# A change to a kernel

A Trainium2 kernel in raw Bass. Each change is traced through the code before it is run; then its result is given, and at the end why.

## The inputs

From the reference program:

~~~python
D_MODEL = 2048
BATCH = 1
SEQ = 256
DEPTH = 1
N_MEM = 256
MEM_HEADS = 4
MEM_HD = 256
BRANCH_WIDTH = 1024
MEM_WIDTH = MEM_HEADS * MEM_HD
HG_HEADS = 8
HG_DK = 128
HG_DV = 128
HG_WIDTH = HG_HEADS * HG_DK
HG_CHUNK = 64
MLA_HEADS = 8
MLA_Q_RANK = 512
MLA_KV_RANK = 512
MLA_NOPE = 128
MLA_ROPE = 64
MLA_V = 128
MLA_QK = MLA_NOPE + MLA_ROPE
MLA_WIDTH = MLA_HEADS * MLA_V
ROPE_THETA = 10000.0
Q_BLOCK = 128
N_BRANCH = 3
D_FF = -(-8 * D_MODEL // (3 * 256)) * 256
ALPHA = (2.0 * DEPTH) ** 0.25
BETA = (8.0 * DEPTH) ** -0.25
LN_EPS = 1e-5
RMS_EPS = 1e-6
IN_SPLITS = (HG_WIDTH, HG_WIDTH, HG_WIDTH, HG_WIDTH, HG_WIDTH,
             MLA_Q_RANK, MLA_KV_RANK, MLA_ROPE, MEM_WIDTH, N_BRANCH * D_MODEL)
IN_WIDTH = sum(IN_SPLITS)
kernel_name = "hybrid_hgrn2_mla_memory_deepnorm_encoder"
_drawn_inputs = setup_inputs
def setup_inputs(seed: int = 0) -> dict:
    key = jax.random.key(seed)
    ks = jax.random.split(key, 24)
    f32 = jnp.float32
    L = DEPTH
    def nrm(k, shape, scale):
        return jax.random.normal(k, shape, f32) * scale
    def gain(k, shape):
        return 1.0 + 0.02 * jax.random.normal(k, shape, f32)
    return {
        "x": nrm(ks[0], (BATCH, SEQ, D_MODEL), 1.0),
        "mem": nrm(ks[1], (BATCH, N_MEM, D_MODEL), 1.0),
        "positions": jnp.tile(jnp.arange(SEQ, dtype=jnp.int32)[None, :], (BATCH, 1)),
        "ln_emb_g": gain(ks[2], (D_MODEL,)),
        "ln_emb_b": nrm(ks[3], (D_MODEL,), 0.02),
        "hgrn_lb_logits": nrm(ks[4], (2, DEPTH + 1, HG_WIDTH), 0.5),
        "w_in": nrm(ks[5], (L, D_MODEL, IN_WIDTH), D_MODEL ** -0.5),
        "hgrn_norm_g": gain(ks[6], (L, HG_DV)),
        "mla_g_cq": gain(ks[7], (L, MLA_Q_RANK)),
        "mla_g_ckv": gain(ks[8], (L, MLA_KV_RANK)),
        "mla_w_uq": nrm(ks[9], (L, MLA_Q_RANK, MLA_HEADS * MLA_QK), MLA_Q_RANK ** -0.5),
        "mla_w_ukv": nrm(ks[10], (L, MLA_KV_RANK, MLA_HEADS * (MLA_NOPE + MLA_V)), MLA_KV_RANK ** -0.5),
        "mem_w_kv": nrm(ks[11], (L, D_MODEL, 2 * MEM_WIDTH), D_MODEL ** -0.5),
        "w_branch": nrm(ks[12], (L, N_BRANCH, BRANCH_WIDTH, D_MODEL), BETA * BRANCH_WIDTH ** -0.5),
        "w_o": nrm(ks[13], (L, D_MODEL, D_MODEL), BETA * D_MODEL ** -0.5),
        "ln1_g": gain(ks[14], (L, D_MODEL)),
        "ln1_b": nrm(ks[15], (L, D_MODEL), 0.02),
        "w_ffn_gate": nrm(ks[16], (L, D_MODEL, D_FF), D_MODEL ** -0.5),
        "w_ffn_up": nrm(ks[17], (L, D_MODEL, D_FF), D_MODEL ** -0.5),
        "w_ffn_down": nrm(ks[18], (L, D_FF, D_MODEL), BETA * D_FF ** -0.5),
        "ln2_g": gain(ks[19], (L, D_MODEL)),
        "ln2_b": nrm(ks[20], (L, D_MODEL), 0.02),
    }
def setup_inputs(seed=0):
    import zlib
    import numpy as np
    out = dict(_drawn_inputs(seed))
    spreads = {}
    factors = {'mem': 3.369,
     'ln_emb_b': 2.709,
     'hgrn_lb_logits': 8.0,
     'hgrn_norm_g': 177.424,
     'mla_g_cq': 8.0,
     'mla_g_ckv': 8.0,
     'mla_w_uq': 3.732,
     'mla_w_ukv': 3.011,
     'mem_w_kv': 3.171,
     'ln1_g': 2.673,
     'ln2_g': 24.731,
     'ln2_b': 24.382,
     'ln1_b': 6.073}
    for name, (base, spread) in spreads.items():
        noise = np.random.default_rng([zlib.crc32(name.encode()), seed]).standard_normal(out[name].shape)
        drawn = base * np.exp(spread * noise) if base else spread * noise
        out[name] = __import__('jax').numpy.asarray(drawn.astype(out[name].dtype))
    for name, factor in factors.items():
        out[name] = (out[name] * factor).astype(out[name].dtype)
    return out
~~~

## The kernel

This version passes the check below. Parts that the changes do not touch are left out, as marked.

~~~python
from contextlib import ExitStack
import numpy as np
import concourse.bass as bass
from concourse import mybir
F32 = mybir.dt.float32
F32R = mybir.dt.float32r
I32 = mybir.dt.int32
ALU = mybir.AluOpType
ACT = mybir.ActivationFunctionType
P = 128
D = 2048
T = 256
TT = T // P
KD = D // P
BW = 1024
NB = BW // P
RANK = 512
KR = RANK // P
HEADS = 8
NOPE, ROPE, VD = 128, 64, 128
# ... lines 21 to 25 left out
ALPHA = 2.0 ** 0.25
LN_EPS, RMS_EPS = 1e-5, 1e-6
MLA_SCALE = float(NOPE + ROPE) ** -0.5
MEM_SCALE = float(MEM_HD) ** -0.5
# ... lines 30 to 33 left out
ROUND = 12582912.0
PHASES = [("mem_k", 8), ("mem_v", 8), ("c_q", 4), ("c_kv", 4), ("f_fw", 8), ("f_bw", 8), ("q_hg", 8), ("i_hg", 8),
          ("uq_nope", 2), ("uq_rope", 1), ("uk", 2), ("uv", 2), ("k_rope", 1), ("q_mem", 8), ("g_hg", 8),
          ("gates", 48), ("branch", 24), ("w_o", 16), ("ffn", 88), ("down", 44)]
FIRST = {}
PIECES = 0
# ... lines 40 to 46 stand in the diff
_g = 0
# ... lines 48 to 54 stand in the diff
STATS_SLOT, NORM_SLOT = 6, 8
CONST_SLOT = 16
LN_SLOT = 11
HG_SLOT, HG_STEPS, PAIRS = FIRST["i_hg"] + 1, 13, 4
HG_END = HG_SLOT + HG_STEPS * PAIRS + 3
ATTN_SLOTS = [FIRST["q_mem"] + 4 + 4 * u for u in range(HEADS)] + [HG_END + 10 + 3 * u for u in range(MEM_HEADS)]
assert ATTN_SLOTS[-1] + 4 < FIRST["branch"]
# ... lines 62 to 67 left out
    def at(self, m):
        assert self.step % m == 0
        return self.c % m
# ... lines 71 to 75 left out
def hg_count(pair, step):
    return 11 * pair + (step if step < 10 else 10)
def encoder_program(nc, stream, mem_t, x, pos, ln_rows, lb_logits, hg_gain, c_gains, inv_freq, identity, level_masks,
# ... lines 79 to 83 left out
    def at(name, kb, shape, dt=F32):
        return nc.alloc_sbuf_tensor_at(name, [P] + shape, dt, offset=base + int(kb * KB))
# ... lines 86 to 88 left out
    act_hi = at("act_hi", 64, [KD, T], F32R)
    act_lo = at("act_lo", 80, [KD, T], F32R)
    ln2_rows = at("ln2_rows", 64, [2, D])
    ident = at("ident", 96, [P])
    masks = at("masks", 96.5, [7, P], I32)
    ones = at("ones", 100, [P])
# ... lines 95 to 97 left out
    small = at("small", 102.5, [256])
    f_fw = at("f_fw", 104, [HEADS, T])
    f_bw = at("f_bw", 112, [HEADS, T])
    q_hg = at("q_hg", 120, [HEADS, T])
    v_hg = at("v_hg", 128, [TT, BW])
# ... lines 103 to 113 left out
    yh_hi = at("yh_hi", 104, [NB, T], F32R)
    yh_lo = at("yh_lo", 112, [NB, T], F32R)
    g_hg = at("g_hg", 128, [HEADS, T])
    q_mem = at("q_mem", 120, [NB, T])
    k_mem = at("k_mem", 128, [NB, T])
    v_mem = at("v_mem", 136, [2, TT, 512])
# ... lines 120 to 126 stand in the diff
    c_lo = at("c_lo", 204, [2 * KR, T], F32R)
    ym_hi = at("ym_hi", 196, [NB, T], F32R)
    ym_lo = at("ym_lo", 204, [NB, T], F32R)
# ... lines 130 to 137 stand in the diff
    mem_raw = at("mem_raw", 164, [KD, T])
    mem_hi = at("mem_hi", 180, [KD, T], F32R)
    mem_lo = at("mem_lo", 196, [KD, T], F32R)
    h_tok = at("h_tok", 104, [TT, D])
    ln0_rows = at("ln0_rows", 120, [2, D])
    gate = at("gate", 176, [3, TT, 512])
    merged = at("merged", 120, [2, TT, 512])
    product = at("product", 128, [TT, 512])
    z = at("z", 196, [TT, D])
# ... lines 147 to 149 left out
    silu = at("silu", 212, [TT, 512])
    ff = at("ff", 216, [TT, 512])
    def cols(a, b):
        return small[:, a:b]
    lbl = small[:, 0:32].rearrange("p (d l h) -> p d l h", d=2, l=2)
    lb = small[:, 32:48].rearrange("p (d h) -> p d h", d=2)
    lb_rest = small[:, 48:64].rearrange("p (d h) -> p d h", d=2)
    lb_max = small[:, 64:80].rearrange("p (d h) -> p d h", d=2)
    hgain = cols(80, 81)
    invf = cols(81, 82)
    cgain = cols(84, 84 + 2 * KR)
    rope_sign = cols(92, 93)
    head_rows = cols(93, 95)
    mv = small[:, 96:100].rearrange("p (t k) -> p t k", t=2)
    rstd = cols(100, 102)
# ... lines 165 to 170 stand in the diff
        side = [ctx.enter_context(nc.psum_tensor(f"side{i}", [P, 512], F32)) for i in range(4)]
        def sem(name):
            return ctx.enter_context(nc.semaphore(name))
        raw_full = [sem(f"raw_full{i}") for i in range(4)]
        h_ready = sem("h_ready")
        l_ready = sem("l_ready")
        piece_used = sem("piece_used")
        pair_free = [sem(f"pair_free{i}") for i in range(2)]
# ... lines 179 to 184 left out
        const_in = sem("const_in")
        ident_in = sem("ident_in")
        ones_set = sem("ones_set")
# ... lines 188 to 193 left out
        turned = sem("turned")
        turned_h = sem("turned_h")
        turned_l = sem("turned_l")
        f_done = sem("f_done")
        lb_diff = sem("lb_diff")
        lb_exp = sem("lb_exp")
# ... lines 200 to 209 stand in the diff
        swapped = sem("swapped")
        rope_turned = sem("rope_turned")
        k_rotated = sem("k_rotated")
        kz_done = sem("kz_done")
        hg_made = sem("hg_made")
        hg_packed_q = sem("hg_packed_q")
# ... lines 216 to 252 left out
        def turn_bank(b, k0):
            if k0 and b >= 6:
                return side[b - 6][:]
            if k0 and b >= 4:
                return pair[(GROUP["w_o"] + 3) % 2][:, b - 4, :]
            return side[b % 4][:]
        def unit_at(n, later):
            return ATTN_SLOTS.index(n - later) if n - later in ATTN_SLOTS else None
        def wait_taken(eng, g):
            g = g if isinstance(g, Nth) else Nth(g)
            eng.wait_ge(pair_free[g.at(2)], g.over(2) + 1)
# ... lines 264 to 267 left out
        def _(sp):
            def phase(name, pattern, **sizes):
                return stream[FIRST[name]:FIRST[name] + dict(PHASES)[name]].rearrange(pattern, **sizes)
            def columns_of_two(n):
                half = 4 * 256
                for name in TWO_BY_256:
                    j = n.c - FIRST[name]
                    if 0 <= j < dict(PHASES)[name]:
# ... lines 276 to 281 stand in the diff
                        else:
                            c, m, q = j // 8, j // 4 % 2, j % 4
                            src = phase(name, "(c h m f) p e -> m f c p h e", h=2, m=2, f=2)[m, q // 2]
                            src = src[c] if n.i is None else src[bass.ds(n.i, 1)].rearrange("o p h e -> p (o h) e")
                        return src[:, :, q % 2 * half:(q % 2 + 1) * half]
            def load(n):
# ... lines 288 to 290 left out
                if part is None:
                    src, dst = stream[n.c] if n.i is None else stream[bass.ds(n.value(), 1)]\
                        .rearrange("o p c -> p (o c)"), raw[:, n.at(4), :]
                else:
                    src, dst = part, raw[:, n.at(4), :].rearrange("p (h c) -> p h c", h=2)
# ... lines 296 to 302 stand in the diff
                    a += 4 * rounds
                for n in range(a, b):
                    load(Nth(n))
            def gain_and_bias(dst, row, r, done):
                sp.dma_start(dst[:, r, :], ln_rows[row + r:row + r + 1, :].to_broadcast([P, D])).then_inc(done, 16)
            for c in range(8):
                two = slice(2 * c, 2 * c + 2)
# ... lines 310 to 315 left out
            for t in range(TT):
# ... lines 317 to 322 left out
            sp.dma_start(ident[:], identity).then_inc(ident_in, 16)
            loads(10, 12)
            sp.dma_start(masks[:], level_masks).then_inc(const_in, 16)
            sp.dma_start(small[:, 0:32], lb_logits).then_inc(const_in, 16)
            sp.dma_start(hgain, hg_gain).then_inc(const_in, 16)
            sp.dma_start(invf, inv_freq).then_inc(const_in, 16)
            sp.dma_start(cgain, c_gains).then_inc(const_in, 16)
            sp.dma_start(cols(92, 95), head_mask).then_inc(const_in, 16)
            sp.dma_start(cos[:].bitcast(I32), pos.to_broadcast([P, T])).then_inc(const_in, 16)
            loads(12, 20)
            sp.wait_ge(h_done, 8)
            for t in range(TT):
# ... lines 335 to 348 left out
            first = FIRST["branch"]
            loads(HG_END + 13, first)
            for k in range(12):
# ... lines 352 to 358 left out
                if k >= 3:
                    wait_taken(sp, GROUP["branch"] + k - 3)
# ... lines 361 to 363 left out
            first = FIRST["w_o"]
# ... lines 365 to 376 left out
            with sp.Fori(0, 11) as i:
                for j in range(8):
                    load(Nth(FIRST["ffn"] + j, i, 8))
# ... lines 380 to 385 left out
            for t in range(TT):
                for c in range(4):
                    part = slice(c * 512, (c + 1) * 512)
                    sp.wait_ge(out_rows, 4 * t + c + 1)
                    sp.dma_start(out[t * P:(t + 1) * P, part], z[:, t, part]).then_inc(out_done, 16)
            sp.wait_ge(out_done, 16 * 4 * TT)
        @block.gpsimd
        def _(pool):
            pool.memset(ones[:], 1.0).then_inc(ones_set, 1)
            def hg_pack_k(p, s):
# ... lines 396 to 401 left out
                if s == 11:
                    pool.wait_ge(hg_taken, hg_count(p, 9) + 1)
                    o = q_hg[:, 2 * p:2 * p + 2, :]
                    pool.tensor_tensor(dst, o, o, ALU.mult).then_inc(hg_packed_k, 1)
# ... lines 406 to 409 left out
                if s == 0:
                    pool.tensor_tensor(dst, pre_c[:], pre_d[:], ALU.add).then_inc(hg_packed_k, 1)
                    return
                w = 1 << (s - 1)
                for hand, src in ((0, pre_c), (1, pre_d)):
                    last = pool.tensor_copy(
# ... lines 416 to 428 stand in the diff
                    hg_pack_k(*now)
        @block.scalar
        def _(act):
            steps = [0]
            def chain(ins):
                steps[0] += 1
                ins.then_inc(act_step, 1)
                act.wait_ge(act_step, steps[0])
            def split_hi(n):
                act.wait_ge(raw_full[n.at(4)], (Nth(n.c // 4, n.i, n.step // 4).value() + 1) * 16)
                act.activation(weight_hi[:, n.at(4), :], raw[:, n.at(4), :], ACT.Copy).then_inc(h_ready, 1)
            def ended(n):
                act.wait_ge(piece_used, n.value() if isinstance(n, Nth) else n)
            def spill_group(n, g, unit, token_major=False):
                ended(n)
                for j in range(2 if token_major else 1):
# ... lines 445 to 447 left out
                    if token_major:
                        src = pair[g % 2][:, j, :]
                        dst = spill[:, w % 4, :]
                    else:
                        src = pair[g % 2][:, :, 0:T]
                        dst = spill[:, w % 4, :].rearrange("p (b t) -> p b t", b=2)
                    ins = act.activation(dst, src, ACT.Copy)
                    if j == (1 if token_major else 0):
                        ins.then_inc(pair_free[g % 2], 1)
                        wait_taken(act, g)
                    else:
                        chain(ins)
                    act.dma_start(scratch[w], spill[:, w % 4, :]).then_inc(spilled[w % 4], 16)
            def take(n, g, dst, func, columns=T):
                ended(n)
                act.activation(dst, pair[g % 2][:, :, 0:columns], func).then_inc(pair_free[g % 2], 1)
            for c in range(8):
                two = slice(2 * c, 2 * c + 2)
                act.wait_ge(mem_in[c], 16)
                act.activation(mem_hi[:, two, :], mem_raw[:, two, :], ACT.Copy).then_inc(mem_h, 1)
# ... lines 468 to 476 left out
            def root(k):
                act.wait_ge(var_ready, k + 1)
                r = rstd[:, k % 2:k % 2 + 1]
                act.activation(r, r, ACT.Sqrt).then_inc(root_ready, 1)
            def turned_part(b, k0):
                act.wait_ge(turned, k0 + b + 1)
                t, k = b // 4, 4 * (b % 4)
                act.activation(act_hi[:, k:k + 4, t * P:(t + 1) * P],
                               turn_bank(b, k0).rearrange("p (k t) -> p k t", k=4), ACT.Copy).then_inc(turned_h, 1)
            def load_table(func):
                act.activation(spare, hgain, func)
            def slot(n):
# ... lines 489 to 491 left out
                if n == CONST_SLOT:
                    act.wait_ge(lb_diff, 1)
                    act.activation(small[:, 0:32], small[:, 0:32], ACT.Exp).then_inc(lb_exp, 1)
# ... lines 495 to 501 left out
                for name, unit, count in (("mem_k", U_KM, 8), ("q_mem", U_QM, 8), ("g_hg", U_G, 8)):
                    j = n - FIRST[name]
                    if 2 <= j <= count and j % 2 == 0:
                        if name == "q_mem" and j == 2:
                            act.wait_ge(kz_done, 1)
                        spill_group(n, GROUP[name] + j // 2 - 1, unit + j // 2 - 1)
                j = n - FIRST["mem_v"]
                if j in (4, 8):
                    spill_group(n, GROUP["mem_v"] + j // 4 - 1, U_VM + 2 * (j // 4 - 1), True)
                j = n - FIRST["gates"]
                if 4 <= j <= 44 and j % 4 == 0:
                    spill_group(n, GROUP["gates"] + j // 4 - 1, U_GATES + 2 * (j // 4 - 1), True)
                for name, dst, func in (("f_fw", f_fw, ACT.Sigmoid), ("f_bw", f_bw, ACT.Sigmoid),
                                        ("q_hg", q_hg, ACT.Silu)):
                    j = n - FIRST[name]
                    if 2 <= j <= 8 and j % 2 == 0:
                        if name == "f_fw" and j == 2:
                            act.wait_ge(h_saved, 32)
                            act.wait_ge(turned, 8)
                        take(n, GROUP[name] + j // 2 - 1, dst[:, j - 2:j, :], func)
                j = n - FIRST["i_hg"]
# ... lines 523 to 539 stand in the diff
                        for b in range(2):
                            two = 2 * (j - 1) + b
                            take(n, GROUP[name] + two, dst[:, 2 * two:2 * two + 2, :], ACT.Copy)
                if n == FIRST["uq_rope"] + 1:
                    for w in range(4):
                        act.wait_ge(spilled[w], 16 * 2)
                    for b in range(2):
                        take(n, GROUP["uq_rope"] + b, rope_x[:, 2 * b:2 * b + 2, :], ACT.Copy)
# ... lines 548 to 550 left out
                if 1 <= j <= 2:
                    take(n, GROUP["uv"] + j - 1, v_mla[:, :, (j - 1) * 512:j * 512], ACT.Copy, 512)
                if n == FIRST["k_rope"] + 1:
                    act.wait_ge(q_rotated, 1)
                    ended(n)
                    g = GROUP["k_rope"]
                    act.activation(rope_x[:, 0, :], pair[g % 2][:, 0, 0:T], ACT.Copy).then_inc(pair_free[g % 2], 1)
# ... lines 558 to 560 left out
                if now and now[1] <= 8:
# ... lines 562 to 566 left out
                    if s == 0:
                        last = act.activation(q_hat[:, k % 2], q_hg[:, 2 * p:2 * p + 2, :], ACT.Copy)
                    else:
                        w = 1 << (s - 1)
                        for hand, src in ((0, pre_b), (1, pre_a)):
                            last = act.activation(
                                q_hat[:, k % 2].rearrange("p h (b e c) -> p (h b) e c", e=2, c=w)[:, :, hand, :],
                                src[:].rearrange("p h (b e c) -> p (h b) e c", e=2, c=w)[:, :, hand, :], ACT.Copy)
                    last.then_inc(hg_packed_q, 1)
                now = hg_at(n, 3)
                if now and now[1] == 11:
                    act.wait_ge(hg_taken, hg_count(*now) + 1)
                    act.activation(hg_rs[:], hg_rs[:], ACT.Sqrt).then_inc(hg_root, 1)
                if n == HG_END + 2:
                    act.wait_ge(g_back, 16)
                    act.activation(g_hg[:], g_hg[:], ACT.Sigmoid).then_inc(g_open, 1)
                if n == HG_END + 4:
                    act.wait_ge(hg_gated, 1)
                    act.activation(yh_hi[:], q_hg[:], ACT.Copy).then_inc(yh_h, 1)
                attention(n)
            def attention(n):
                u = unit_at(n, 1)
                if u is not None:
# ... lines 590 to 592 left out
                    scale = MLA_SCALE if u < HEADS else MEM_SCALE
                    for t in range(TT):
                        last = act.activation(prob[:, t, :], side[2][:, t * T:(t + 1) * T], ACT.Exp,
                                              bias=row_max[:, t:t + 1], scale=scale,
                                              accum_out=row_sum[:, t:t + 1])
                    last.then_inc(exped, 1)
# ... lines 599 to 606 left out
                if u is not None:
                    act.wait_ge(valued, u + 1)
                    if u < HEADS:
                        act.activation(ym_hi[:, u, :], side[3][:, 0:T], ACT.Copy).then_inc(y_h, 1)
# ... lines 611 to 650 left out
            def turned_ff(c):
                for t in range(TT):
                    act.wait_ge(ff_turned, c * 2 + (t + 1))
                    act.activation(ff_hi[:, bass.ds(c * 4, 4), t * P:(t + 1) * P],
                                   side[t][:].rearrange("p (k t) -> p k t", k=4), ACT.Copy).then_inc(ff_h, 1)
            def ffn_columns(i, first):
# ... lines 657 to 660 left out
                for j in range(8):
# ... lines 662 to 664 left out
                    if j == 3:
                        ended(nth(n + 4))
                        wait_taken(act, Nth(g - 1) if first else Nth(g - 1, i, 2))
                        act.activation(silu[:], pair[g % 2][:], ACT.Silu).then_inc(pair_free[g % 2], 1)
# ... lines 669 to 680 left out
        def _(dve):
            steps = [0]
            def chain(ins):
                steps[0] += 1
                ins.then_inc(dve_step, 1)
                dve.wait_ge(dve_step, steps[0])
            def split_lo(n):
                dve.wait_ge(h_ready, (n + 1).value())
                dve.tensor_tensor(weight_lo[:, n.at(4), :], raw[:, n.at(4), :], weight_hi[:, n.at(4), :].bitcast(F32),
                                  ALU.subtract).then_inc(l_ready, 1)
# ... lines 691 to 700 left out
            def row_stats(k, last):
# ... lines 702 to 704 left out
                dve.tensor_scalar(rstd[:, t:t + 1], mv[:, t, 1:2], LN_EPS, None, ALU.add).then_inc(var_ready, 1)
# ... lines 706 to 709 left out
            def norm_part(t, c, src, rows, done):
# ... lines 711 to 714 left out
                dve.scalar_tensor_tensor(out=v, in0=v, scalar=rstd[:, t:t + 1], in1=rows[:, 1, part], op0=ALU.mult,
                                         op1=ALU.add).then_inc(done, 1)
# ... lines 717 to 723 left out
            def lower_bounds(first):
                if first:
                    dve.wait_ge(const_in, 16 * 7)
                    chain(dve.tensor_tensor(lb_max, lbl[:, :, 0, :], lbl[:, :, 1, :], ALU.max))
                    for layer in range(2):
                        ins = dve.tensor_tensor(lbl[:, :, layer, :], lbl[:, :, layer, :], lb_max, ALU.subtract)
                    ins.then_inc(lb_diff, 1)
# ... lines 731 to 736 left out
            def angles():
# ... lines 738 to 747 left out
                dve.tensor_scalar(turns, turns, -1.0, float(np.pi / 2), ALU.mult, ALU.add).then_inc(angle, 1)
            def rotate(dst, blocks, k):
# ... lines 750 to 753 left out
                dve.tensor_tensor(other, other, s, ALU.mult).then_inc(rope_turned, 1)
                dve.wait_ge(rope_turned, k + 1)
                return dve.scalar_tensor_tensor(out=dst, in0=other, scalar=rope_sign, in1=x, op0=ALU.mult, op1=ALU.add)
            def hg_make(p, s):
# ... lines 758 to 764 left out
                if s == 0:
                    if p == 0:
                        for g in (2, 3):
                            wait_taken(dve, GROUP["q_hg"] + g)
# ... lines 769 to 772 left out
                    dve.tensor_tensor(pre_b[:], q_hg[:, hs, :], f_bw[:, hs, :], ALU.mult).then_inc(hg_made, 1)
# ... lines 774 to 779 left out
                def totals(tot, f):
                    if s == 2:
                        return f[:, hs, :].rearrange("p h (b e) -> p (h b) e", e=2)
                    at_ = 2 * T - 4 * T // w
# ... lines 784 to 787 left out
                for a, hand, tot, f in ((pre_a, 1, tot_fw, f_fw), (pre_b, 0, tot_bw, f_bw),
                                        (pre_c, 0, tot_fw, f_fw), (pre_d, 1, tot_bw, f_bw)):
                    by = totals(tot, f)[:, :, 1 - hand:2 - hand].to_broadcast([P, 2 * n, w])
                    last = dve.tensor_tensor(blocks(a, hand), blocks(a, hand), by, ALU.mult)
                if s < 8:
                    at_ = 2 * T - 4 * T // (2 * w)
                    for tot, f in ((tot_fw, f_fw), (tot_bw, f_bw)):
                        pairs = totals(tot, f)
                        flat = tot[:].rearrange("p h t -> p (h t)")
                        last = dve.tensor_tensor(flat[:, at_:at_ + 2 * n], pairs[:, :, 0], pairs[:, :, 1], ALU.mult)
                last.then_inc(hg_made, 1)
            def hg_take(p, s):
# ... lines 800 to 802 left out
                bank = side[k % 2]
# ... lines 804 to 809 left out
                elif s <= 7:
                    mask = masks[:, s - 1:s, :].to_broadcast([P, 4, P])
                    dve.copy_predicated(att[:].rearrange("p h m t -> p (h m) t"), mask,
                                        bank[:].rearrange("p (b t) -> p b t", b=4)).then_inc(hg_taken, 1)
# ... lines 814 to 818 left out
                else:
                    dve.tensor_scalar(hg_rs[:], bank[:].rearrange("p (h t) -> p h t", h=2), 1.0 / P, RMS_EPS, ALU.mult,
                                      ALU.add).then_inc(hg_taken, 1)
# ... lines 822 to 827 left out
            def attention(n):
                u = unit_at(n, 1)
                if u is not None:
# ... lines 831 to 834 left out
                    scale = MLA_SCALE if u < HEADS else MEM_SCALE
                    dve.tensor_scalar(row_max, row_max, -scale, None, ALU.mult).then_inc(maxed, 1)
                u = unit_at(n, 2)
                if u is not None:
                    dve.wait_ge(exped, u + 1)
                    chain(dve.reciprocal(row_sum, row_sum))
                    for t in range(TT):
                        last = dve.tensor_scalar(prob[:, t, :], prob[:, t, :], row_sum[:, t:t + 1], None, ALU.mult)
                    last.then_inc(p_done, 1)
            def attention_lo(n):
                u = unit_at(n, 4)
                if u is not None:
# ... lines 847 to 850 left out
                    else:
                        b = 2 * (u - HEADS)
                        dve.tensor_tensor(yc_lo[:, b:b + 2, :], side[3][:].rearrange("p (k t) -> p k t", k=2),
                                          yc_hi[:, b:b + 2, :].bitcast(F32), ALU.subtract).then_inc(y_l, 1)
            def slot(n):
# ... lines 856 to 866 left out
                if n in (STATS_SLOT, STATS_SLOT + 1):
                    t = n - STATS_SLOT
                    dve.wait_ge(x_in[t], 16)
                    for c in range(4):
                        last = part_stats(t, c, h_tok)
                    row_stats(t, last)
# ... lines 873 to 887 left out
                for d, (name, f) in enumerate((("f_fw", f_fw), ("f_bw", f_bw))):
                    j = n - FIRST[name]
                    if 2 <= j <= 8 and j % 2 == 0:
                        wait_taken(dve, GROUP[name] + j // 2 - 1)
                        for h in (j - 2, j - 1):
                            last = dve.tensor_scalar(f[:, h, :], f[:, h, :], lb_rest[:, d, h:h + 1], lb[:, d, h:h + 1],
# ... lines 894 to 915 stand in the diff
                    dve.wait_ge(trig, 2)
                    rotate(q_rope[:], 4, 0).then_inc(q_rotated, 1)
                if n == FIRST["k_rope"] + 2:
                    wait_taken(dve, GROUP["k_rope"])
                    rotate(rope_x[:, 1:2, :], 1, 1).then_inc(k_rotated, 1)
                    dve.wait_ge(k_rotated, 1)
                    for h in range(2):
                        last = dve.tensor_scalar(k_rope[:, h, :], rope_x[:, 1, :], head_rows[:, h:h + 1], None, ALU.mult)
                    last.then_inc(kz_done, 1)
                if n == HG_END + 3:
                    dve.wait_ge(g_open, 1)
                    dve.wait_ge(hg_normed, 4)
                    dve.tensor_tensor(q_hg[:], q_hg[:], g_hg[:], ALU.mult).then_inc(hg_gated, 1)
                if n == HG_END + 5:
                    dve.wait_ge(yh_h, 1)
                    dve.tensor_tensor(yh_lo[:], q_hg[:], yh_hi[:].bitcast(F32), ALU.subtract).then_inc(yh_l, 1)
                attention_lo(n)
            for n in range(1, FIRST["branch"]):
                slot(n)
            n = FIRST["branch"]
            split_lo(Nth(n + LOOK))
            g0 = GROUP["branch"]
            def lo_of_merged(c):
                for t in range(TT):
                    dve.wait_ge(merged_h, 2 * c + t + 1)
                    hi = act_hi[:, 4 * c:4 * c + 4, t * P:(t + 1) * P]
                    dve.tensor_tensor(act_lo[:, 4 * c:4 * c + 4, t * P:(t + 1) * P],
                                      side[(2 * c + t) % 4][:].rearrange("p (k t) -> p k t", k=4), hi.bitcast(F32),
                                      ALU.subtract).then_inc(merged_l, 1)
            for k in range(12):
# ... lines 946 to 955 left out
                dve.tensor_tensor(dst, pair[group % 2][:], gate[:, k % 3], ALU.mult).then_inc(pair_free[group % 2], 1)
                wait_taken(dve, group)
                if b:
                    dve.tensor_tensor(acc, acc, product[:], ALU.add).then_inc(merge_part if b == 1 else merged_sum, 1)
# ... lines 960 to 962 left out
            def residual(g, c):
                zc = z[:, :, c * 512:(c + 1) * 512]
                dve.scalar_tensor_tensor(out=zc, in0=zc, scalar=ALPHA, in1=pair[g % 2][:], op0=ALU.mult, op1=ALU.add)\
                   .then_inc(pair_free[g % 2], 1)
                wait_taken(dve, g)
                for t in range(TT):
                    last = part_stats(t, c, z)
                return last
            def last_residual(g, k):
                t = k % 2
                zc = z[:, t, 3 * 512:4 * 512]
                ins = dve.scalar_tensor_tensor(out=zc, in0=zc, scalar=ALPHA, in1=pair[g % 2][:, t, :], op0=ALU.mult,
# ... lines 975 to 977 left out
                else:
                    ins.then_inc(pair_free[g % 2], 1)
# ... lines 980 to 1011 left out
            def lo_of_ff(c):
                for t in range(TT):
                    dve.wait_ge(ff_h, c * 2 + (t + 1))
                    dst = bass.ds(c * 4, 4)
                    dve.tensor_tensor(ff_lo[:, dst, t * P:(t + 1) * P],
                                      side[t][:].rearrange("p (k t) -> p k t", k=4),
                                      ff_hi[:, dst, t * P:(t + 1) * P].bitcast(F32), ALU.subtract).then_inc(ff_l, 1)
            def ffn_columns(i, first):
# ... lines 1020 to 1027 left out
                wait_taken(dve, Nth(g) if first else Nth(g, i, 2))
                dve.tensor_tensor(ff[:], pair[(g + 1) % 2][:], silu[:], ALU.mult).then_inc(pair_free[(g + 1) % 2], 1)
# ... lines 1030 to 1053 left out
        def _(pe):
# ... lines 1055 to 1060 left out
            def features(n, out, width, column, kts, k0, hi, lo, first, last, parts=None):
                w_hi = weight_hi[:, n.at(4), :].rearrange("p (k c) -> p k c", c=width)
                w_lo = weight_lo[:, n.at(4), :].rearrange("p (k c) -> p k c", c=width)
                for k in range(kts):
# ... lines 1065 to 1070 left out
                    mm = pe.matmul(out, w_lo[:, k, f], hi[:, a, :], start=False, stop=last and k == kts - 1)
                return mm
            def tokens(n, g, k0, hi, lo, first, last, tiles=(0, 1)):
# ... lines 1074 to 1078 left out
                for t in tiles:
                    out = pair[g % 2][:, t, :].rearrange("p (h c) -> p h c", h=2)
                    for k in range(4):
# ... lines 1082 to 1084 left out
                        mm = pe.matmul(out, lo[:, k0 + k, tok], w_hi[:, k, :], start=False, stop=last and k == 3)
                return mm
            def f_piece(n, g, half, hi, lo, halves=2, parts=None, between=None):
# ... lines 1088 to 1090 left out
                for b in range(2):
                    mm = features(n, pair[g.at(2)][:, b, 0:T], 256, b * P, 8, 8 * half, hi, lo, half == 0,
# ... lines 1093 to 1095 left out
                mm.then_inc(piece_used, 1)
            def t_piece(n, g, quarter, quarters, hi, lo, between=None):
# ... lines 1098 to 1100 left out
                first, last = quarter == 0, quarter == quarters - 1
                if between:
                    tokens(n, g, 4 * quarter, hi, lo, first, last, (0,))
                    between()
                    mm = tokens(n, g, 4 * quarter, hi, lo, first, last, (1,))
                else:
                    mm = tokens(n, g, 4 * quarter, hi, lo, first, last)
                mm.then_inc(piece_used, 1)
            def tile_by_tile(n, g, count, quarters, hi, lo, between=None):
                for t in range(TT):
                    for q in range(quarters - count, quarters):
                        m = n - quarters + q
                        mm = tokens(Nth(m), g, 4 * q, hi, lo, q == 0, q == quarters - 1, (t,))
                        if t == 1:
                            mm.then_inc(piece_used, 1)
                            if between:
                                between(q)
                    if t == 0:
                        mm.then_inc(tile_summed, 1)
            def four_blocks(n, g, hi, lo, k0):
                begin(n)
                for b in range(4):
                    if b % 2 == 0:
                        begin_group(g + b // 2)
                    mm = features(n, pair[(g + b // 2) % 2][:, b % 2, 0:T], 512, b * P, 4, k0, hi, lo, True, True)
                mm.then_inc(piece_used, 1)
            def turn(b, src, k0, rows):
# ... lines 1128 to 1135 left out
                for j in range(4):
                    mm = pe.transpose(turn_bank(b, k0)[:, j * P:(j + 1) * P], src[:, t, (k + j) * P:(k + j + 1) * P],
                                      ident[:])
                mm.then_inc(turned, 1)
            def hg_multiply(p, s):
# ... lines 1141 to 1143 left out
                bank = side[k % 2]
                if k >= 2:
                    pe.wait_ge(hg_taken, k - 1)
                if s <= 8:
                    pe.wait_ge(hg_packed_q, 9 * p + s + 1)
                    pe.wait_ge(hg_packed_k, 10 * p + s + 1)
                    for h in range(2):
                        for m in range(TT):
                            keys = m if s < 8 else 1 - m
                            mm = pe.matmul(bank[:, (2 * h + m) * P:(2 * h + m + 1) * P],
                                           k_hat[:, k % 2, h, keys * P:(keys + 1) * P],
                                           q_hat[:, k % 2, h, m * P:(m + 1) * P], start=True, stop=True)
                elif s == 9:
                    pe.wait_ge(hg_taken, k)
                    for h in range(2):
                        for m in range(TT):
                            o = bank[:, (2 * h + m) * P:(2 * h + m + 1) * P]
                            v = slice((2 * p + h) * VD, (2 * p + h + 1) * VD)
                            pe.matmul(o, v_hg[:, m, v], att[:, h, m, :], start=True, stop=False)
                            mm = pe.matmul(o, v_hg[:, 1 - m, v], att_x[:, h, m, :], start=False, stop=True)
                else:
                    pe.wait_ge(hg_packed_k, 10 * (p + 1))
                    mm = pe.matmul(bank[:], ones[:], k_hat[:, k % 2].rearrange("p h t -> p (h t)"), start=True,
                                   stop=True)
                mm.then_inc(hg_mult, 1)
            def attention(n):
                u = unit_at(n, 2)
                if u is not None:
# ... lines 1172 to 1174 left out
                    for k in range(2):
                        for t in range(TT):
                            at_ = k * T + t * P
                            mm = pe.transpose(side[3][:, at_:at_ + P], prob[:, t, k * P:(k + 1) * P], ident[:])
                    mm.then_inc(p_turned, 1)
                u = unit_at(n, 3)
                if u is not None:
                    pe.wait_ge(pt_done, u + 1)
                    if u < HEADS:
                        for k in range(2):
                            mm = pe.matmul(side[3][:, 0:T], v_mla[:, k, u * VD:(u + 1) * VD], prob_t[:, k, :],
                                           start=k == 0, stop=k == 1)
                    else:
                        for b in range(2):
                            f = (2 * (u - HEADS) + b) * P
                            for k in range(2):
                                mm = pe.matmul(side[3][:, b * T:(b + 1) * T],
                                               v_mem[:, f // 512, k, f % 512:f % 512 + P], prob_t[:, k, :],
                                               start=k == 0, stop=k == 1)
                    mm.then_inc(valued, 1)
                u = unit_at(n, 0)
# ... lines 1196 to 1202 stand in the diff
                        pe.wait_ge(mem_back, 48)
                    for t in range(TT):
                        out, tok = side[2][:, t * T:(t + 1) * T], slice(t * P, (t + 1) * P)
                        if u < HEADS:
                            pe.matmul(out, q_nope[:, u, tok], k_nope[:, u, :], start=True, stop=False)
                            mm = pe.matmul(out, q_rope[:, u // 2, tok], k_rope[:, u % 2, :], start=False, stop=True)
                        else:
                            for j in range(2):
                                b = 2 * (u - HEADS) + j
                                mm = pe.matmul(out, q_mem[:, b, tok], k_mem[:, b, :], start=j == 0, stop=j == 1)
                    mm.then_inc(scored, 1)
            def after(n):
                if LN_SLOT <= n < LN_SLOT + 4:
# ... lines 1216 to 1229 stand in the diff
                attention(n)
            def f_phase(name, count, hi, lo):
                for j in range(count):
                    n = FIRST[name] + j
                    parts = mem_l if name == "mem_k" and j < 2 else None
                    f_piece(Nth(n), Nth(GROUP[name] + j // 2), j % 2, hi, lo, parts=parts)
                    after(n)
            def t_phase(name, count, quarters, hi, lo):
                for j in range(count):
                    n = FIRST[name] + j
                    t_piece(Nth(n), GROUP[name] + j // quarters, j % quarters, quarters, hi, lo)
                    after(n)
# ... lines 1242 to 1252 stand in the diff
                for j in range(4):
                    f_piece(Nth(FIRST["f_fw"] + 4 + j, i, 4), Nth(GROUP["f_fw"] + 2 + j // 2, i, 2), j % 2, act_hi,
                            act_lo)
            t_phase("i_hg", 8, 4, act_hi, act_lo)
            for name, c in (("uq_nope", 0), ("uq_rope", 0), ("uk", 1)):
                pe.wait_ge(c_lo_done, c + 1)
                for j in range(GROUPS[name] // 2):
                    n = FIRST[name] + j
                    four_blocks(Nth(n), GROUP[name] + 2 * j, c_hi, c_lo, KR * c)
                    after(n)
            for j in range(2):
                n = FIRST["uv"] + j
                begin_group(GROUP["uv"] + j)
                tokens(Nth(n), GROUP["uv"] + j, KR, c_hi, c_lo, True, True).then_inc(piece_used, 1)
                after(n)
# ... lines 1268 to 1270 left out
            features(n, pair[GROUP["k_rope"] % 2][:, 0, 0:T], P, 0, KD, 0, act_hi, act_lo, True, True)\
                .then_inc(piece_used, 1)
            after(n.c)
            f_phase("q_mem", 8, act_hi, act_lo)
            f_phase("g_hg", 8, act_hi, act_lo)
            t_phase("gates", 48, 4, act_hi, act_lo)
            pe.wait_ge(yh_l, 1)
            pe.wait_ge(y_l, UNITS_ATTN)
            def turn_tokens(src, bank):
                for j in range(4):
                    mm = pe.transpose(bank[:, j * P:(j + 1) * P], src[:, j * P:(j + 1) * P], ident[:])
                return mm
            def turn_merged(c):
                pe.wait_ge(merged_sum, c + 1)
                for t in range(TT):
                    if c >= 2:
                        pe.wait_ge(merged_l, 2 * c + t - 3)
                    turn_tokens(merged[:, c % 2, t, :], side[(2 * c + t) % 4]).then_inc(m_turned, 1)
# ... lines 1289 to 1311 left out
            def turn_ff(c):
                pe.wait_ge(pair_free[(GROUP["ffn"] + 1) % 2], Nth(GROUP["ffn"] + 1).over(2) + 1 + c)
                for t in range(TT):
                    turn_tokens(ff[:, t, :], side[t]).then_inc(ff_turned, 1)
# ... lines 1316 to 1338 left out
    at, begin = 0, {}
# ... lines 1340 to 1424 left out
~~~

## The check

Each version is built for the chip and then run in the instruction-level simulator with its race detector on. The run must end, and the outputs must be finite and agree with the reference within bounds. A version can fail by a data race, a semaphore race, a deadlock, NaN or inf, wrong values, a read of memory that it has not written, or a refusal by the build. The simulator fills memory that was never written with NaN and refuses most reads of bytes that still belong to an earlier tile. The race detector takes semaphore waits and drains, with what follows from them, as order. Queue order serves between TensorE's matmuls and transposes, except in the row-tile case below; on another engine it does not order a compute instruction's write after an earlier compute instruction's read, whatever the distance. It also counts as data races, when nothing orders them, two engines on one PSUM bank and 32-partition quadrant, reads included; two matmuls from different row tiles of one tiling mode into one bank and quadrant; and two Pool instructions in which different Q7 cores both read or both write the same 16 partitions, the cores being counted from each operand's start partition. A wait on an engine's compute instruction covers its earlier compute instructions. Most reads of SBUF or PSUM bytes last written under another tensor's name are refused, padding included.

## Change 1, to the kernel above

~~~diff
--- before.py
+++ after.py
@@ -40,7 +40,7 @@
 for _name, _count in PHASES:
     FIRST[_name] = PIECES
     PIECES += _count
-GROUPS = {"mem_k": 4, "mem_v": 2, "q_mem": 4, "g_hg": 4, "f_fw": 4, "f_bw": 4, "q_hg": 4, "i_hg": 2, "c_q": 2, "c_kv": 2,
+GROUPS = {"mem_k": 4, "mem_v": 2, "q_mem": 4, "g_hg": 4, "f_fw": 4, "f_bw": 4, "q_hg": 4, "i_hg": 2, "c_q": 1, "c_kv": 1,
           "uq_nope": 4, "uq_rope": 2, "uk": 4, "uv": 2, "k_rope": 1, "gates": 12, "branch": 12, "w_o": 4, "ffn": 22,
           "down": 4}
 GROUP = {}
@@ -48,7 +48,7 @@
 for _name, _count in PHASES:
     GROUP[_name] = _g
     _g += GROUPS[_name]
-TWO_BY_256 = ("gates", "branch", "ffn")
+TWO_BY_256 = ("c_q", "c_kv", "gates", "branch", "ffn")
 U_KM, U_VM, U_QM, U_G, U_GATES = 0, 4, 8, 12, 16
 LOOK = 2
 UNITS = U_GATES + 24
@@ -120,7 +120,7 @@
     q_nope = at("q_nope", 160, [HEADS, T])
     q_rope = at("q_rope", 168, [4, T])
     k_nope = at("k_nope", 172, [HEADS, T])
-    c_raw = at("c_raw", 180, [2 * KR, T])
+    c_tok = at("c_tok", 180, [2, TT, RANK])
     k_rope = at("k_rope", 180, [2, T])
     v_mla = at("v_mla", 188, [TT, BW])
     c_hi = at("c_hi", 196, [2 * KR, T], F32R)
@@ -130,8 +130,7 @@
     yc_hi = at("yc_hi", 160, [NB, T], F32R)
     yc_lo = at("yc_lo", 168, [NB, T], F32R)
     spill = at("spill", 212, [4, 512])
-    c_sq = at("c_sq", 136, [KR, T])
-    c_rs = at("c_rs", 140, [T])
+    c_sq = at("c_sq", 136, [RANK])
     rope_x = at("rope_x", 212, [4, T])
     rope_swapped = at("rope_swapped", 216, [4, T])
     prob = at("prob", 220, [2, T])
@@ -165,6 +164,7 @@
     row_max = cols(104, 106)
     row_sum = cols(106, 108)
     spare = cols(108, 109)
+    c_ss = small[:, 110:114].rearrange("p (j t) -> p j t", j=2)
     stats = small[:, 128:176].rearrange("p (t c k) -> p t c k", t=2, c=4)
     with ExitStack() as ctx:
         pair = [ctx.enter_context(nc.psum_tensor(f"pair{i}", [P, 2, 512], F32)) for i in range(2)]
@@ -200,10 +200,11 @@
         angle = sem("angle")
         trig = sem("trig")
         c_squared = sem("c_squared")
-        c_summed = sem("c_summed")
         c_var = sem("c_var")
         c_root = sem("c_root")
+        c_inverse = sem("c_inverse")
         c_scaled = sem("c_scaled")
+        c_turned = sem("c_turned")
         c_hi_done = sem("c_hi_done")
         c_lo_done = sem("c_lo_done")
         q_rotated = sem("q_rotated")
@@ -276,6 +277,9 @@
                         if name == "gates":
                             c, b, q = j // 12, j // 4 % 3, j % 4
                             src = phase(name, "(c h b f) p e -> c b f p h e", h=2, b=3, f=2)[c, b, q // 2]
+                        elif name in ("c_q", "c_kv"):
+                            q = j
+                            src = phase(name, "(h f) p e -> f p h e", h=2)[q // 2]
                         elif name == "branch":
                             c, b, q = j // 6, j // 2 % 3, j % 2
                             src = phase(name, "(c h b) p e -> c b p h e", h=2, b=3)[c, b]
@@ -296,7 +300,7 @@
                 sp.dma_start(dst, src).then_inc(raw_full[n.at(4)], 16)
             def loads(a, b):
                 rounds = (b - a) // 4
-                if rounds > 1 and b <= FIRST["gates"]:
+                if rounds > 1 and (b <= FIRST["c_q"] or FIRST["f_fw"] <= a and b <= FIRST["gates"]):
                     with sp.Fori(0, rounds) as i:
                         for j in range(4):
                             load(Nth(a + j, i, 4))
@@ -416,13 +420,6 @@
                         dst.rearrange("p h (b e c) -> p (h b) e c", e=2, c=w)[:, :, hand, :],
                         src[:].rearrange("p h (b e c) -> p (h b) e c", e=2, c=w)[:, :, hand, :])
                 last.then_inc(hg_packed_k, 1)
-            for j in range(2):
-                for g in range(2):
-                    wait_taken(pool, GROUP["c_q"] + 2 * j + g)
-                if j:
-                    pool.wait_ge(c_summed, j)
-                c = c_raw[:, KR * j:KR * (j + 1), :]
-                pool.tensor_tensor(c_sq[:], c, c, ALU.mult).then_inc(c_squared, 1)
             for n in range(HG_SLOT, HG_END + 1):
                 now = hg_at(n, 0)
                 if now:
@@ -523,17 +520,28 @@
                 if j in (4, 8):
                     c = j // 4 - 1
                     take(n, GROUP["i_hg"] + c, v_hg[:, :, c * 512:(c + 1) * 512], ACT.Copy, 512)
-                j = n - FIRST["c_q"]
-                if 2 <= j <= 8 and j % 2 == 0:
-                    take(n, GROUP["c_q"] + j // 2 - 1, c_raw[:, j - 2:j, :], ACT.Copy)
                 for j in range(2):
-                    if n == FIRST["c_q"] + 5 + 4 * j:
+                    first, bank = FIRST["c_q"] + 4 * j, pair[(GROUP["c_q"] + j) % 2]
+                    if n == first + 4:
+                        ended(n)
+                        for t in range(TT):
+                            ins = act.activation(c_sq[:], bank[:, t, :], ACT.Square, accum_out=c_ss[:, j, t:t + 1])
+                            if t == 0:
+                                chain(ins)
+                        ins.then_inc(c_squared, 1)
                         act.wait_ge(c_var, j + 1)
-                        act.activation(c_rs[:], c_rs[:], ACT.Sqrt).then_inc(c_root, 1)
-                    if n == FIRST["c_q"] + 6 + 4 * j:
-                        act.wait_ge(c_scaled, j + 1)
-                        act.activation(c_hi[:, KR * j:KR * (j + 1), :], c_raw[:, KR * j:KR * (j + 1), :], ACT.Copy)\
-                           .then_inc(c_hi_done, 1)
+                        act.activation(c_ss[:, j, :], c_ss[:, j, :], ACT.Sqrt).then_inc(c_root, 1)
+                    if n == first + 5:
+                        act.wait_ge(c_inverse, j + 1)
+                        for t in range(TT):
+                            act.activation(c_tok[:, j, t, :], bank[:, t, :], ACT.Copy, scale=c_ss[:, j, t:t + 1])\
+                               .then_inc(c_scaled if t == 0 else pair_free[(GROUP["c_q"] + j) % 2], 1)
+                    if n == first + 6:
+                        act.wait_ge(c_turned, j + 1)
+                        act.wait_ge(const_in, 16 * 7)
+                        for k in range(KR):
+                            act.activation(c_hi[:, KR * j + k, :], side[2 + k // 2][:, k % 2 * T:(k % 2 + 1) * T],
+                                           ACT.Copy, scale=cgain[:, KR * j + k:KR * j + k + 1]).then_inc(c_hi_done, 1)
                 for name, dst in (("uq_nope", q_nope), ("uk", k_nope)):
                     j = n - FIRST[name]
                     if 1 <= j <= 2:
@@ -894,22 +902,22 @@
                                                      ALU.mult, ALU.add)
                         last.then_inc(f_done, 1)
                 for j in range(2):
-                    if n == FIRST["c_q"] + 5 + 4 * j:
-                        dve.wait_ge(c_summed, j + 1)
-                        dve.tensor_scalar(c_rs[:], side[2][:, 0:T], 1.0 / RANK, RMS_EPS, ALU.mult, ALU.add)\
+                    first = FIRST["c_q"] + 4 * j
+                    if n == first + 4:
+                        dve.wait_ge(c_squared, j + 1)
+                        dve.tensor_scalar(c_ss[:, j, :], c_ss[:, j, :], 1.0 / RANK, RMS_EPS, ALU.mult, ALU.add)\
                            .then_inc(c_var, 1)
-                    if n == FIRST["c_q"] + 6 + 4 * j:
                         dve.wait_ge(c_root, j + 1)
-                        chain(dve.reciprocal(c_rs[:], c_rs[:]))
-                        for b in range(KR * j, KR * (j + 1)):
-                            last = dve.scalar_tensor_tensor(out=c_raw[:, b, :], in0=c_raw[:, b, :],
-                                                            scalar=cgain[:, b:b + 1], in1=c_rs[:],
-                                                            op0=ALU.mult, op1=ALU.mult)
-                        last.then_inc(c_scaled, 1)
-                        s = slice(KR * j, KR * (j + 1))
-                        dve.wait_ge(c_hi_done, j + 1)
-                        dve.tensor_tensor(c_lo[:, s, :], c_raw[:, s, :], c_hi[:, s, :].bitcast(F32), ALU.subtract)\
-                           .then_inc(c_lo_done, 1)
+                        dve.reciprocal(c_ss[:, j, :], c_ss[:, j, :]).then_inc(c_inverse, 1)
+                    if n == first + 6:
+                        for k in range(KR):
+                            b = KR * j + k
+                            dve.wait_ge(c_hi_done, KR * j + 2 * (k // 2) + 2)
+                            last = dve.scalar_tensor_tensor(out=c_lo[:, b, :],
+                                                            in0=side[2 + k // 2][:, k % 2 * T:(k % 2 + 1) * T],
+                                                            scalar=cgain[:, b:b + 1], in1=c_hi[:, b, :].bitcast(F32),
+                                                            op0=ALU.mult, op1=ALU.subtract)
+                        last.then_inc(c_lo_done, 1)
                 if n == FIRST["uq_rope"] + 2:
                     for b in range(2):
                         wait_taken(dve, GROUP["uq_rope"] + b)
@@ -1196,7 +1204,7 @@
                 if u is not None:
                     if u == 0:
                         pe.wait_ge(kz_done, 1)
-                        pe.wait_ge(c_var, 2)
+                        pe.wait_ge(c_lo_done, 2)
                     else:
                         pe.wait_ge(exped, u)
                     if u == HEADS:
@@ -1216,14 +1224,17 @@
                     for b in (2 * (n - LN_SLOT), 2 * (n - LN_SLOT) + 1):
                         turn(b, h_tok, 0, h_done)
                 for j in range(2):
-                    if n == FIRST["c_q"] + 4 + 4 * j:
-                        pe.wait_ge(ones_set, 1)
-                        pe.wait_ge(c_squared, j + 1)
+                    if n == FIRST["c_q"] + 5 + 4 * j:
+                        pe.wait_ge(c_scaled, j + 1)
+                        wait_taken(pe, GROUP["c_q"] + j)
                         if j:
-                            pe.wait_ge(c_var, j)
-                        for b in range(KR):
-                            mm = pe.matmul(side[2][:, 0:T], ones[:], c_sq[:, b, :], start=b == 0, stop=b == KR - 1)
-                        mm.then_inc(c_summed, 1)
+                            pe.wait_ge(c_lo_done, j)
+                        for k in range(KR):
+                            for t in range(TT):
+                                at_ = k % 2 * T + t * P
+                                mm = pe.transpose(side[2 + k // 2][:, at_:at_ + P], c_tok[:, j, t, k * P:(k + 1) * P],
+                                                  ident[:])
+                        mm.then_inc(c_turned, 1)
                 now = hg_at(n, 1)
                 if now:
                     hg_multiply(*now)
@@ -1242,11 +1253,13 @@
             f_phase("mem_k", 8, mem_hi, mem_lo)
             t_phase("mem_v", 8, 4, mem_hi, mem_lo)
             pe.wait_ge(turned_l, 8)
-            f_phase("c_q", 4, act_hi, act_lo)
-            f_phase("c_kv", 4, act_hi, act_lo)
+            t_phase("c_q", 4, 4, act_hi, act_lo)
+            t_phase("c_kv", 4, 4, act_hi, act_lo)
+            pe.wait_ge(ones_set, 1)
             f_piece(Nth(FIRST["f_fw"]), Nth(GROUP["f_fw"]), 0, act_hi, act_lo)
             after(FIRST["f_fw"])
             f_piece(Nth(FIRST["f_fw"] + 1), Nth(GROUP["f_fw"]), 1, act_hi, act_lo)
+            after(FIRST["f_fw"] + 1)
             f_piece(Nth(FIRST["f_fw"] + 2), Nth(GROUP["f_fw"] + 1), 0, act_hi, act_lo)
             f_piece(Nth(FIRST["f_fw"] + 3), Nth(GROUP["f_fw"] + 1), 1, act_hi, act_lo)
             with pe.Fori(0, 5) as i:
~~~

### Trace

1. Hunks in order.
- GROUPS: c_q and c_kv go from 2 groups to 1 each. TWO_BY_256 gains both names.
- c_raw (180 KiB, 8 KiB) becomes c_tok [2,2,512], also 8 KiB. c_sq shrinks from 4 KiB to 2 KiB at 136, c_rs goes, and c_ss takes small columns 110 to 114.
- Semaphores: c_summed leaves; c_inverse and c_turned arrive.
- SP: a source pattern for the two phases, and a new condition for rolled loads.
- Pool: the squaring block goes.
- ACT: squares with accumulation, Sqrt, scaled copy to c_tok, gained copy from side[2] and side[3] to c_hi.
- DVE: variance, reciprocal, c_lo from side[2] and side[3].
- PE: transposes replace the ones matmuls. t_phase replaces f_phase, the ones_set wait moves, after(25) is added, and attention waits on c_lo_done.

2. Numbering. Pieces: c_q 16..19, c_kv 20..23, f_fw 24..31. Groups: mem_k 0..3, mem_v 4,5, c_q 6, c_kv 7, f_fw 8..11. Formerly f_fw began at 10, so every later group falls by two and keeps its parity. The rolled f_piece loop uses `GROUP["f_fw"] + 2 + j // 2`, which moves with it. `w_o` parity in `turn_bank` is also unchanged.

3. Do the weights arrive in the order that tokens needs? The old f_phase shows the stream: piece 0 is features 0..255 with k tiles 0..7, piece 1 the same features with 8..15, pieces 2 and 3 the upper features. `"(h f) p e -> f p h e"` makes h the feature half and f the K half. Quarter 0 takes f=0, e 0..1023, which is k 0..3; quarter 1 takes f=0, e 1024..2047, k 4..7; quarter 3 takes f=1, upper half, k 12..15. t_piece passes k0 = 4*quarter, so these match. The destination `"p (h c) -> p h c"` is [128,2,1024], the source shape. The view of w_hi inside tokens is left out; gates reaches it through the same table and t_phase.

4. Rolled loads. The c_q source ignores n.i, so a rolled load would repeat piece data. loads(12,20): two rounds, b=20 exceeds 16 and a=12 is below 24, so it is unrolled. A call starting at 20 is unrolled too. A rolled one must end by 16 or start at 24 or later and end by 80, and contains no c piece. The advance `a += 4*rounds` sits in the rolled branch by its indentation. Closed.

5. Group 6 on ACT. Slot 20: `ended(n)` waits piece_used 20, so pieces 16..19 are complete in pair[0]. Square t=0 writes c_sq and c_ss[:,0,0], and chain waits for it; t=1 rewrites c_sq and increments c_squared. DVE waits 1, rewrites both columns, c_var=1; ACT takes Sqrt, c_root=1; DVE takes the reciprocal, c_inverse=1. ACT slot 21 waits for that before using the column as scale. At slot 24 the next c_sq write follows ACT's earlier wait on c_var 1, which followed c_squared. No write-after-write is left open. Reads of PSUM by ACT and a [P,1] SBUF scale are legal operands.

6. Can PE overwrite pair[0] while ACT reads it in slot 21? Pieces 20..23 go to pair[1]. Group 8 opens at piece 24; even if its own group wait is unseen, PE's after(21) executed `wait_taken(pe, GROUP["c_q"] + j)`: pair_free[0] >= 6//2+1 = 4, from groups 0,2,4,6, the last posted by t=1. For j=1, after(25) waits pair_free[1] >= 4 (groups 1,3,5,7) before group 9 at piece 26. Pieces 24 and 25 use pair[0] while ACT reads pair[1]. Banks stay apart.

7. Transposes. c_scaled >= 1 covers c_tok t=0 and the pair_free wait covers t=1. k=3, t=1 writes side[3] columns 384..511 from c_tok columns 384..511. c_hi block k reads side[2+k//2] at (k%2)*256, 256 tokens: k=3 gets 256..511 of side[3], correct. Ident was used at slots 11..14 by the same engine; its own wait in turn is left out. Earlier contents of side[2] and side[3] were h turns; `pe.wait_ge(turned_l, 8)` precedes c_q, and the low halves follow the high ones, so ACT's and DVE's reads there are over.

8. Do ACT and DVE meet in a side bank? ACT at slot 22 posts c_hi_done 1,2 for side[2] and 3,4 for side[3]. DVE waits 2 for k=0,1 and 4 for k=2,3. For j=1 the waits are 6,6,8,8. DVE enters each bank only when ACT has left it. PE's second set waits c_lo_done 1, after DVE's last read, which itself followed c_hi_done 4. Both banks are free.

9. Gain. ACT waits const_in 112 = 16*7, all seven constant loads. DVE reads cgain after c_hi_done, which inherits that. c_lo is side*gain minus c_hi, one PSUM input and one SBUF input. Normalisation: accumulated squares /512 + eps, root, inverse, per token on the partition axis. It is the old formula.

10. Bytes. c_tok 180..188 lies over mem_hi, c_hi 196..204 and c_lo 204..212 over mem_lo. The last mem piece is 15, and ACT had waited piece_used 20 by then; DVE's write comes after ACT. k_rope at 180 is written at slot 65, while the c_tok reads ended before c_turned 2. c_sq uses a subset of its former range and is not read back. c_ss 110..114 touches neither spare (108) nor stats (128..176).

11. Is a cycle possible? ACT slot 20 needs DVE slot 20, which needs ACT's squares, which need piece 19. PE after(21) needs ACT slot 21, which needs c_inverse. ACT slot 22 needs c_turned from after(21), and DVE slot 22 follows ACT slot 22. For j=1 the chain is slot 24, slot 25, after(25), slot 26. In ACT slot 26 the f_fw take comes first: ended(26) needs piece 25, already issued before after(25)'s waits on ACT slot 25; h_saved depends on SP alone. If splits run LOOK=2 ahead, pieces up to 27 are prepared by slot 25. No cycle.

12. Was after(25) needed, and is it harmless? It triggers j=1 (16+5+4). hg_at begins near slot 49 and attention at 68, so nothing else fires. Without it c_turned 2 would be missing; the line `after(FIRST["f_fw"] + 1)` supplies it.

13. Removed Pool block. Pool's next work begins at HG_SLOT; the wait at the head of hg_pack_k is left out, but PE and DVE in those steps do not depend on c_squared from Pool. ones is still ordered for PE by `pe.wait_ge(ones_set, 1)` before the gated-recurrence matmuls. Attention's first side[2] write waits c_lo_done 2, covering both side banks. No printed line still names c_summed, c_raw or c_rs.

14. Weighing. No fault found on the printed lines. The riskiest access is DVE's read of side[2] and side[3] beside ACT's, closed by `dve.wait_ge(c_hi_done, KR * j + 2 * (k // 2) + 2)`. What remains is the unseen weight view in tokens and the builder's treatment of a Copy with a pointer scale; ACTIVATE as the Trainium skill's "ScalarE: Activation LUTs" gives it applies a scale of either kind. The forecast is a pass.

Verdict before the run: it passes the check (chance of passing: 86 in 100).

### Result

The version passed the check.

## Why change 1 passed

A near version failed with a data race:

~~~text
PsumBankConflict: PSUM bank conflict (core 0): DVE READ(side2) and the earlier Activation READ(side2) both use PSUM bank 6, partitions 0-31, and nothing orders them: the earlier instruction is Activation instruction #69 and engine DVE is only synchronized with Activation instructions through #68.
Prior Instruction I-999 : ACT Activation out=[dt.float32r@c_hi_89_set+256:[[2048, 128], [1, 256]]] in=[dt.float32@side2_set+256:[[512, 128], [1, 256]], 0, dt.float32@small_61_set+85:[[256, 128], [1, 1]], 0] func=ActivationFunctionType.Copy  update:S[c_hi_done]++1
[cut]
~~~

From that version to this one:

~~~diff
--- before.py
+++ after.py
@@ -913,5 +913,5 @@
                         for k in range(KR):
                             b = KR * j + k
-                            dve.wait_ge(c_hi_done, b + 1)
+                            dve.wait_ge(c_hi_done, KR * j + 2 * (k // 2) + 2)
                             last = dve.scalar_tensor_tensor(out=c_lo[:, b, :],
                                                             in0=side[2 + k // 2][:, k % 2 * T:(k % 2 + 1) * T],
@@ -1260,4 +1260,5 @@
             after(FIRST["f_fw"])
             f_piece(Nth(FIRST["f_fw"] + 1), Nth(GROUP["f_fw"]), 1, act_hi, act_lo)
+            after(FIRST["f_fw"] + 1)
             f_piece(Nth(FIRST["f_fw"] + 2), Nth(GROUP["f_fw"] + 1), 0, act_hi, act_lo)
             f_piece(Nth(FIRST["f_fw"] + 3), Nth(GROUP["f_fw"] + 1), 1, act_hi, act_lo)
~~~

The easiest break is the sharing of `side[2]` and `side[3]` by ACT and DVE at slots 22 and 26. ACT reads each bank twice to make `c_hi`, for k=0,1 and k=2,3, posting `c_hi_done` once per block. DVE then reads the same banks for `c_lo`. `dve.wait_ge(c_hi_done, KR * j + 2 * (k // 2) + 2)` gives 2,2,4,4 for j=0 and 6,6,8,8 for j=1, so DVE enters a bank only after ACT's second read of it.

The near version waited `b + 1`. For b=0 that is 1, which covers only ACT's first block. The message names Activation #69, reading side2 at offset 256 with scale column 85, which is `cgain` for b=1. DVE was synchronized only through #68. Which DVE read collided is cut off; likely it was b=0. The data were ready; the bank was shared.

The rule is stated by the check and by the Trainium skill's "PSUM — Partial Sum Buffer": two engines on one bank and quadrant conflict when nothing orders them, even as two reads; the page names disjoint columns too.

In the other direction, `pe.wait_ge(c_lo_done, j)` keeps the second set of transposes behind DVE's last read of the first. The kernel before the change had only DVE read `side[2]` here, so this pairing is new.

The trace in hindsight. The forecast was right. Step 8 decided it: it asked whether ACT and DVE meet in a side bank and recounted the waits as 6,6,8,8 for j=1, naming 2 and 4 for j=0, which agrees with the code. No step's conclusion proved false, though step 11's aside that `h_saved` depends on SP alone is too strong: SP itself stands behind `sp.wait_ge(h_done, 8)` after `loads(12, 20)`, and nothing in the outcome turned on it. Steps 3, 6, 7 and 13 leaned in part on left-out lines: the `w_hi` view inside `tokens`, the group wait, the identity wait in `turn`, and the head of `hg_pack_k`. Step 6 did not need its unseen wait, since `wait_taken(pe, GROUP["c_q"] + j)` closes it. The pass settles for the check the two doubts left in step 14, the weight view and a Copy with a pointer scale. Behaviour on a chip was not run.

To carry over. When a change lets ACT and DVE both read one PSUM bank, check that each wait covers the other engine's last access to the whole bank, not merely the block whose data is needed.
